# A change to a kernel

A Trainium2 kernel in Tile for eight cores. Each change is traced through the code before it is run; then its result is given, and at the end why.

## The inputs

From the reference program:

~~~python
D_MODEL = 1024
BATCH = 1
SEQ = 512
DEPTH = 1
N_HEADS = 8
HEAD_DIM = 64
V_DIM = 2 * HEAD_DIM
QK_WIDTH = N_HEADS * 2 * HEAD_DIM
ATTN_WIDTH = N_HEADS * V_DIM
Q_BLOCK = 128
SSM_WIDTH = D_MODEL // 2
SSM_GROUP = 16
SSM_GROUPS = SSM_WIDTH // SSM_GROUP
SSM_STATE = 64
DT_MIN = 1e-3
DT_MAX = 1e-1
D_FF = 4 * D_MODEL
N_BUCKETS = 32
MAX_DISTANCE = 128
EPS = 1e-6
IN_WIDTH = 2 * QK_WIDTH + ATTN_WIDTH + SSM_WIDTH + 2 * D_MODEL
SPLITS = [QK_WIDTH, 2 * QK_WIDTH, 2 * QK_WIDTH + ATTN_WIDTH,
          2 * QK_WIDTH + ATTN_WIDTH + SSM_WIDTH,
          2 * QK_WIDTH + ATTN_WIDTH + SSM_WIDTH + D_MODEL]
kernel_name = 'hybrid_diffattn_s5_gated_block'
~~~

The reference program's inputs, by name, type and shape, before any split over the cores:

~~~text
x: bfloat16 [1, 512, 1024]
g_mix: bfloat16 [1, 1024]
w_in: bfloat16 [1, 1024, 5632]
lambda_q1: bfloat16 [1, 64]
lambda_k1: bfloat16 [1, 64]
lambda_q2: bfloat16 [1, 64]
lambda_k2: bfloat16 [1, 64]
subln_g: bfloat16 [1, 128]
rel_bias: bfloat16 [32, 8]
ssm_a_re: bfloat16 [1, 32, 64]
ssm_a_im: bfloat16 [1, 32, 64]
ssm_log_dt: bfloat16 [1, 32]
ssm_b_re: bfloat16 [1, 32, 64, 16]
ssm_b_im: bfloat16 [1, 32, 64, 16]
ssm_c_re: bfloat16 [1, 32, 16, 64]
ssm_c_im: bfloat16 [1, 32, 16, 64]
ssm_d: bfloat16 [1, 512]
w_glu: bfloat16 [1, 512, 2048]
w_out: bfloat16 [1, 1024, 1024]
g_mlp: bfloat16 [1, 1024]
w1: bfloat16 [1, 1024, 4096]
w2: bfloat16 [1, 4096, 1024]
g_final: bfloat16 [1024]
~~~

## The kernel

This version passes the check below.

~~~python
import math
import ml_dtypes
import numpy as np
import concourse.bass as bass
from concourse import mybir
from concourse.masks import make_identity
AX = ("core_a", "core_b", "hbm")
BF = mybir.dt.bfloat16
F32 = mybir.dt.float32
FP16 = mybir.dt.float16
ACT = mybir.ActivationFunctionType
ALU = mybir.AluOpType
XAX = mybir.AxisListType.X
GROUPS = [list(range(8))]
EPS = 1e-6
NEG = -1e30
TWO_PI = 2.0 * math.pi
C1 = 6.28125
C2 = TWO_PI - C1
MAGIC = 12582912.0
def input_shard_spec():
    return {
        "rel_bias": (None, AX),
        "ssm_a_re": (None, AX, None),
        "ssm_a_im": (None, AX, None),
        "ssm_log_dt": (None, AX),
        "ssm_b_re": (None, AX, None, None),
        "ssm_b_im": (None, AX, None, None),
        "ssm_c_re": (None, AX, None, None),
        "ssm_c_im": (None, AX, None, None),
        "ssm_d": (None, AX),
        "w1": (None, None, AX),
        "w2": (None, AX, None),
    }
def _bucket_onehot():
    n = np.arange(384)
    rel = 255 - n
    r = np.maximum(rel, 0)
    large = 16 + (
        np.log(np.maximum(r, 1).astype(np.float32) / np.float32(16))
        / np.float32(math.log(128 / 16))
        * np.float32(16)
    ).astype(np.int32)
    large = np.minimum(large, 31)
    b = np.where(r < 16, r, large)
    oh = np.zeros((33, 384), np.float32)
    for i in range(384):
        if rel[i] >= 0:
            oh[b[i], i] = 1.0
        else:
            oh[32, i] = 1.0
    return oh.astype(ml_dtypes.bfloat16)
def _f32_consts():
    p = np.arange(128)
    c = np.zeros((128, 264), np.float32)
    c[:, 0:4] = [1, 2, 3, 4]
    c[:, 4:132] = 4 * np.arange(128)[None, :]
    c[:, 132:260] = ((p[:, None] // 8) == (p[None, :] // 8)) / 1024.0
    c[:, 260] = p // 64 == 0
    c[:, 261] = p // 64 == 1
    c[:, 262] = (p // 16) % 2 == 0
    c[:, 263] = (p // 16) % 2 == 1
    return c
def _sel_consts():
    p = np.arange(128)
    s = np.zeros((128, 8, 128), np.float32)
    for m in range(8):
        s[p, m, (p % 16) * 8 + m] = 1.0
    return s.reshape(128, 1024).astype(ml_dtypes.bfloat16)
def kernel(tc, ins, outs):
    nc = tc.nc
    out = outs[0]
    V, S, P, T, SP = nc.vector, nc.scalar, nc.gpsimd, nc.tensor, nc.sync
    oh_d = nc.inline_tensor(_bucket_onehot(), name="bucket_onehot")
    cf_d = nc.inline_tensor(_f32_consts(), name="f32_consts")
    sel_d = nc.inline_tensor(_sel_consts(), name="sel_consts")
    scr = nc.dram_tensor("toeplitz_scratch", [128, 384], BF)
    with (
        tc.sbuf_pool(name="sb", bufs=1) as sb,
        tc.sbuf_pool(name="wk", bufs=4) as wk,
        tc.psum_pool(name="ps", bufs=4) as ps,
        tc.psum_pool(name="ps2", bufs=2) as ps2,
    ):
        def bank(name, dtype=F32):
            return ps.tile([128, 512 if dtype == F32 else 1024], dtype, name=name, tag="bank")
        def pair(name):
            return ps2.tile([128, 2, 512], F32, name=name, tag="sps")
        def tile(shape, dtype, name):
            return sb.tile(shape, dtype, name=name)
        zero = tile([128, 512], BF, "zero")
        V.memset(zero[:], 0.0)
        ident = tile([128, 128], BF, "ident")
        make_identity(nc, ident[:])
        x_sb = tile([128, 4, 1024], BF, "x_sb")
        xv = ins["x"][0].rearrange("(n p) d -> p n d", p=128)
        prow = tile([1, 768], BF, "prow")
        ldt4 = tile([1, 4], BF, "ldt4")
        gm8 = tile([8, 128], BF, "gm8")
        SP.dma_start(out=x_sb[:, 0, :], in_=xv[:, 0, :])
        SP.dma_start(out=ldt4[:], in_=ins["ssm_log_dt"][:, :])
        SP.dma_start(out=prow[:, 256:512], in_=ins["ssm_a_im"][0].rearrange("g p -> (g p)").unsqueeze(0))
        SP.dma_start(out=x_sb[:, 1, :], in_=xv[:, 1, :])
        SP.dma_start(out=prow[:, 0:256], in_=ins["ssm_a_re"][0].rearrange("g p -> (g p)").unsqueeze(0))
        SP.dma_start(out=gm8[:], in_=ins["g_mix"][0].rearrange("(k p) -> k p", p=128))
        SP.dma_start(out=x_sb[:, 2, :], in_=xv[:, 2, :])
        SP.dma_start(out=x_sb[:, 3, :], in_=xv[:, 3, :])
        pid = SP.partition_id()
        w_in = ins["w_in"][0].rearrange("(k p) c -> p k c", p=128)
        def load_cols(name, base, width):
            t = tile([128, 8, width], BF, name)
            SP.dma_start(out=t[:], in_=w_in[:, :, bass.ds(pid * width + base, width)])
            return t
        wu = load_cols("wu", 3072, 64)
        wq = load_cols("wq", 0, 128)
        wkk = load_cols("wkk", 1024, 128)
        rb = tile([33, 1], BF, "rb")
        V.memset(rb[32:33, :], NEG)
        SP.dma_start(out=rb[0:32, :], in_=ins["rel_bias"][:, :])
        oh = tile([33, 384], BF, "oh")
        SP.dma_start(out=oh[:], in_=oh_d[:, :])
        wvg = tile([128, 8, 3, 128], BF, "wvg")
        for j, base in enumerate((2048, 3584, 4608)):
            SP.dma_start(out=wvg[:, :, j, :], in_=w_in[:, :, bass.ds(pid * 128 + base, 128)])
        lamr = tile([1, 4, 64], BF, "lamr")
        for j, nm_ in enumerate(["lambda_q1", "lambda_k1", "lambda_q2", "lambda_k2"]):
            SP.dma_start(out=lamr[:, j, :], in_=ins[nm_][:, :])
        dcol = tile([64, 1], BF, "dcol")
        SP.dma_start(out=dcol[:], in_=ins["ssm_d"][0].unsqueeze(1))
        sublg = tile([128, 128], BF, "sublg")
        SP.dma_start(out=sublg[:], in_=ins["subln_g"][0].partition_broadcast(128))
        gl8 = tile([16, 128], BF, "gl8")
        SP.dma_start(out=gl8[0:8, :], in_=ins["g_mlp"][0].rearrange("(k p) -> k p", p=128))
        gf8 = tile([8, 128], BF, "gf8")
        SP.dma_start(out=gf8[:], in_=ins["g_final"].rearrange("(k p) -> k p", p=128))
        cf = tile([128, 264], F32, "cf")
        P.dma_start(out=cf[:], in_=cf_d[:, :])
        b_sb = tile([128, 2, 2, 16], BF, "b_sb")
        c_sb = tile([64, 2, 64], BF, "c_sb")
        for j, bn in enumerate(["ssm_b_re", "ssm_b_im"]):
            P.dma_start(out=b_sb[:, j, :, :], in_=ins[bn][0].rearrange("(t g) p h -> (g p) t h", t=2))
        identf = tile([128, 128], F32, "identf")
        make_identity(nc, identf[:])
        for j, cn in enumerate(["ssm_c_re", "ssm_c_im"]):
            P.dma_start(out=c_sb[:, j, :], in_=ins[cn][0].rearrange("g h p -> (g h) p"))
        wglu = tile([128, 4, 2, 128], BF, "wglu")
        wglu_v = ins["w_glu"][0].rearrange("(r g h) c -> r h g c", r=8, g=4)
        for hf in range(2):
            for r in range(8):
                SP.dma_start(
                    out=wglu[r * 16:(r + 1) * 16, :, hf, :],
                    in_=wglu_v[r, :, :, bass.ds(pid * 128 + hf * 1024, 128)],
                )
        wout = tile([128, 8, 1024], BF, "wout")
        SP.dma_start(out=wout[:], in_=ins["w_out"][0].rearrange("(r c) d -> c r d", c=128))
        xo64 = tile([128, 1024], BF, "xo64")
        SP.dma_start(out=xo64[0:64, :], in_=ins["x"][0][bass.ds(pid * 64, 64), :])
        w1 = tile([128, 8, 512], BF, "w1")
        SP.dma_start(out=w1[:], in_=ins["w1"][0].rearrange("(k p) c -> p k c", p=128))
        w2 = tile([128, 4, 1024], BF, "w2")
        SP.dma_start(out=w2[:], in_=ins["w2"][0].rearrange("(k p) c -> p k c", p=128))
        sel = tile([128, 8, 128], BF, "sel")
        SP.dma_start(out=sel[:], in_=sel_d[:, :].rearrange("p (i t) -> p i t", i=8))
        one_f = tile([1, 128], F32, "one_f")
        V.memset(one_f[:], 1.0)
        one_b = tile([1, 1], BF, "one_b")
        V.memset(one_b[:], 1.0)
        epsc = tile([128, 1], F32, "epsc")
        V.memset(epsc[:], EPS)
        mhalf = tile([128, 4], F32, "mhalf")
        V.memset(mhalf[:], -0.5)
        dummy = tile([128, 1], F32, "dummy")
        lr = tile([128, 2, 5], F32, "lr")
        li = tile([128, 2, 5], F32, "li")
        V.memset(lr[:], 1.0)
        V.memset(li[:], 0.0)
        bs = tile([128, 2, 8, 64], BF, "bs")
        V.memset(bs[:], 0.0)
        cl = tile([128, 2, 2, 4, 64], BF, "cl")
        dmask = tile([128, 2, 128], F32, "dmask")
        xs = tile([128, 2, 2, 129], BF, "xs")
        P.memset(xs[:, :, :, 0:1], 0.0)
        P.memset(dmask[:], 1.0)
        P.memset(dmask[:, :, 0:1], 0.0)
        P.memset(cl[:], 0.0)
        P.memset(xo64[64:128, :], 0.0)
        def rsqrt(dst, src, n):
            V.tensor_scalar(dst, src, EPS, None, op0=ALU.add)
            P.tensor_tensor(dst, dst, mhalf[:, 0:n], op=ALU.pow)
        pre = pair("pre")
        for i in range(4):
            T.matmul(pre[:, 0, :], zero[:, 0:128], zero[:], start=True, stop=True)
        V.tensor_copy(
            prow[:, 512:768].rearrange("o (g p) -> o g p", g=4),
            ldt4[:].unsqueeze(2).broadcast_to([1, 4, 64]),
        )
        ssq = tile([128, 4], F32, "ssq")
        x2b = tile([128, 4, 1032], BF, "x2b")
        parts = [x_sb[:, i, :] for i in range(4)]
        for n in range(3):
            S.activation(x2b[:, n, 0:1024], x_sb[:, n, :], ACT.Square, scale=1.0 / 32.0, accum_out=ssq[:, n:n + 1])
        pts = [bank(f"pt{kk}", BF) for kk in range(4)]
        def xpose(n):
            for k in range(8):
                T.transpose(
                    pts[k // 2][:, (k % 2) * 512 + n * 128:(k % 2) * 512 + (n + 1) * 128],
                    x_sb[:, n, k * 128:(k + 1) * 128], ident[:],
                )
        xpose(0)
        xpose(1)
        xpose(2)
        prm = pre[:, 1, :]
        for j in range(6):
            T.matmul(prm[:, 16 + j:17 + j], prow[:, j * 128:(j + 1) * 128], one_b[:], start=True, stop=True)
        T.matmul(prm[:, 0:8], gm8[:], ident[0:8, 0:8], start=True, stop=True)
        xpose(3)
        pcol = tile([128, 3, 2], F32, "pcol")
        V.tensor_copy(pcol[:], prm[:, 16:22].rearrange("p (a t) -> p a t", a=3))
        gcol = tile([128, 8], F32, "gcol")
        V.tensor_copy(gcol[:], prm[:, 0:8])
        dt = tile([128, 2], F32, "dt")
        S.activation(dt[:], pcol[:, 2, :], ACT.Exp)
        V.scalar_tensor_tensor(
            x2b[:, 3, 0:1024], x_sb[:, 3, :], 1.0 / 1024.0, x_sb[:, 3, :], op0=ALU.mult, op1=ALU.mult,
            accum_out=ssq[:, 3:4],
        )
        rstd = tile([128, 4], F32, "rstd")
        rsqrt(rstd[:], ssq[:], 4)
        ar, ai = pcol[:, 0, :], pcol[:, 1, :]
        ard = tile([128, 2], F32, "ard")
        V.tensor_tensor(ard[:], ar, dt[:], op=ALU.mult)
        earg = tile([128, 2, 4], F32, "earg")
        V.tensor_tensor(
            earg[:], cf[:, 0:4].unsqueeze(1).broadcast_to([128, 2, 4]),
            ard[:].unsqueeze(2).broadcast_to([128, 2, 4]), op=ALU.mult,
        )
        mag = tile([128, 2, 4], F32, "mag")
        S.activation(mag[:], earg[:], ACT.Exp)
        S.activation(dummy[:], epsc[:], ACT.Sin)
        xgT = tile([128, 8, 512], BF, "xgT")
        def xg_v(k):
            V.tensor_scalar(
                xgT[:, k, :], pts[k // 2][:, (k % 2) * 512:(k % 2 + 1) * 512], gcol[:, k:k + 1], None, op0=ALU.mult
            )
        def xg_s(k):
            S.activation(
                xgT[:, k, :], pts[k // 2][:, (k % 2) * 512:(k % 2 + 1) * 512], ACT.Copy, scale=gcol[:, k:k + 1]
            )
        th = tile([128, 2], F32, "th")
        V.tensor_tensor(th[:], ai, dt[:], op=ALU.mult)
        kr = tile([128, 2], F32, "kr")
        V.tensor_scalar(kr[:], th[:], 1.0 / TWO_PI, MAGIC, op0=ALU.mult, op1=ALU.add)
        V.tensor_scalar(kr[:], kr[:], MAGIC, None, op0=ALU.subtract)
        V.scalar_tensor_tensor(th[:], kr[:], -C1, th[:], op0=ALU.mult, op1=ALU.add)
        V.scalar_tensor_tensor(th[:], kr[:], -C2, th[:], op0=ALU.mult, op1=ALU.add)
        V.tensor_scalar(th[:], th[:], 1.0 / TWO_PI, None, op0=ALU.mult)
        xg_v(0)
        xg_s(1)
        thb = th[:].unsqueeze(2)
        ans = tile([128, 2, 2, 4], F32, "ans")
        V.tensor_tensor(
            ans[:, :, 0, :], cf[:, 0:4].unsqueeze(1).broadcast_to([128, 2, 4]), thb.broadcast_to([128, 2, 4]),
            op=ALU.mult,
        )
        V.tensor_scalar(ans[:, :, 1, :], ans[:, :, 0, :], 0.25, None, op0=ALU.add)
        ansk = tile([128, 2, 2, 4], F32, "ansk")
        V.tensor_scalar(ansk[:], ans[:], MAGIC, MAGIC, op0=ALU.add, op1=ALU.subtract)
        V.tensor_tensor(ans[:], ans[:], ansk[:], op=ALU.subtract)
        scs = tile([128, 2, 2, 4], F32, "scs")
        S.activation(scs[:], ans[:], ACT.Sin, scale=TWO_PI)
        ang = tile([128, 2, 2, 128], F32, "ang")
        P.tensor_tensor(
            ang[:, :, 0, :], cf[:, 4:132].unsqueeze(1).broadcast_to([128, 2, 128]),
            thb.broadcast_to([128, 2, 128]), op=ALU.mult,
        )
        xg_v(2)
        xg_s(3)
        xg_v(4)
        rrep = tile([128, 4, 128], F32, "rrep")
        V.tensor_copy(rrep[:], rstd[:].unsqueeze(2).broadcast_to([128, 4, 128]))
        xg_v(5)
        xg_s(6)
        xg_v(7)
        pu = bank("pu")
        pq = bank("pq")
        rps = pair("rps")
        for k in range(8):
            T.matmul(pu[0:64, :], wu[:, k, :], xgT[:, k, :], start=(k == 0), stop=(k == 7))
            T.matmul(pq[:], wq[:, k, :], xgT[:, k, :], start=(k == 0), stop=(k == 7))
            if k == 4:
                for n in range(4):
                    T.transpose(rps[:, 0, n * 128:(n + 1) * 128], rrep[:, n, :], identf[:])
        rbc = tile([128, 512], F32, "rbc")
        S.copy(rbc[:], rps[:, 0, :])
        V.tensor_tensor(lr[:, :, 1:5], mag[:], scs[:, :, 1, :], op=ALU.mult)
        V.tensor_tensor(li[:, :, 1:5], mag[:], scs[:, :, 0, :], op=ALU.mult)
        den = tile([128, 2], F32, "den")
        tmp2 = tile([128, 2], F32, "tmp2")
        V.tensor_tensor(den[:], ar, ar, op=ALU.mult)
        V.tensor_tensor(tmp2[:], ai, ai, op=ALU.mult)
        V.tensor_tensor(den[:], den[:], tmp2[:], op=ALU.add)
        V.reciprocal(den[:], den[:])
        nr = tile([128, 2], F32, "nr")
        V.tensor_scalar(nr[:], lr[:, :, 1], -1.0, None, op0=ALU.add)
        ni = li[:, :, 1]
        cr = tile([128, 2], F32, "cr")
        ci = tile([128, 2], F32, "ci")
        tmp3 = tile([128, 2], F32, "tmp3")
        tmp4 = tile([128, 2], F32, "tmp4")
        V.tensor_tensor(cr[:], nr[:], ar, op=ALU.mult)
        V.tensor_tensor(tmp4[:], ni, ai, op=ALU.mult)
        V.tensor_tensor(ci[:], ni, ar, op=ALU.mult)
        V.tensor_tensor(tmp3[:], nr[:], ai, op=ALU.mult)
        V.tensor_tensor(cr[:], cr[:], tmp4[:], op=ALU.add)
        V.tensor_tensor(ci[:], ci[:], tmp3[:], op=ALU.subtract)
        V.tensor_tensor(cr[:], cr[:], den[:], op=ALU.mult)
        V.tensor_tensor(ci[:], ci[:], den[:], op=ALU.mult)
        cer = tile([128, 2, 4], F32, "cer")
        cei = tile([128, 2, 4], F32, "cei")
        tm4 = tile([128, 2, 4], F32, "tm4")
        tm5 = tile([128, 2, 4], F32, "tm5")
        crb = cr[:].unsqueeze(2).broadcast_to([128, 2, 4])
        cib = ci[:].unsqueeze(2).broadcast_to([128, 2, 4])
        V.tensor_tensor(cer[:], lr[:, :, 0:4], crb, op=ALU.mult)
        V.tensor_tensor(tm4[:], li[:, :, 0:4], cib, op=ALU.mult)
        V.tensor_tensor(cei[:], lr[:, :, 0:4], cib, op=ALU.mult)
        V.tensor_tensor(tm5[:], li[:, :, 0:4], crb, op=ALU.mult)
        V.tensor_tensor(cer[:], cer[:], tm4[:], op=ALU.subtract)
        V.tensor_tensor(cei[:], cei[:], tm5[:], op=ALU.add)
        bl = tile([128, 2, 2, 4, 16], F32, "bl")
        bt0 = tile([128, 2, 4, 16], F32, "bt0")
        bt1 = tile([128, 2, 4, 16], F32, "bt1")
        bt2 = tile([128, 2, 4, 16], F32, "bt2")
        bt3 = tile([128, 2, 4, 16], F32, "bt3")
        def bcB(j):
            return b_sb[:, j, :, :].unsqueeze(2).broadcast_to([128, 2, 4, 16])
        def bcE(t_):
            return t_[:].unsqueeze(3).broadcast_to([128, 2, 4, 16])
        P.tensor_tensor(bt1[:], bcE(cei), bcB(1), op=ALU.mult)
        V.tensor_tensor(bt0[:], bcE(cer), bcB(0), op=ALU.mult)
        V.tensor_tensor(bt2[:], bcE(cer), bcB(1), op=ALU.mult)
        V.tensor_tensor(bt3[:], bcE(cei), bcB(0), op=ALU.mult)
        V.tensor_tensor(bl[:, :, 1, :, :], bt2[:], bt3[:], op=ALU.add)
        V.tensor_tensor(bl[:, :, 0, :, :], bt0[:], bt1[:], op=ALU.subtract)
        msk = cf[:, 260:262].unsqueeze(1).unsqueeze(3).broadcast_to([128, 8, 2, 16])
        for t in range(2):
            V.tensor_tensor(
                bs[:, t, :, t * 32:(t + 1) * 32].rearrange("p a (g h) -> p a g h", g=2),
                bl[:, t, :, :, :].rearrange("p r e h -> p (r e) h").unsqueeze(2).broadcast_to([128, 8, 2, 16]),
                msk, op=ALU.mult,
            )
        uT = tile([64, 512], BF, "uT")
        V.tensor_tensor(uT[:], pu[0:64, :], rbc[0:64, :], op=ALU.mult)
        u4 = uT[:].rearrange("p (c j) -> p j c", j=4)
        P.tensor_scalar(ang[:, :, 1, :], ang[:, :, 0, :], 0.25, None, op0=ALU.add)
        dec = tile([128, 2, 2, 128], F32, "dec")
        for t in range(2):
            S.activation(dec[:, t, :, :], dmask[:], ACT.Copy, scale=mag[:, t, 3:4])
        cz = tile([64, 2, 128], BF, "cz")
        for g in range(2):
            S.activation(cz[:, :, g * 64:(g + 1) * 64], c_sb[:], ACT.Copy, scale=cf[0:64, 262 + g:263 + g])
        pkk = bank("pkk")
        for k in range(8):
            T.matmul(pkk[:], wkk[:, k, :], xgT[:, k, :], start=(k == 0), stop=(k == 7))
        pcz = bank("pcz", BF)
        for ri in range(2):
            T.transpose(pcz[:, ri * 64:(ri + 1) * 64], cz[:, ri, :], ident[0:64, 0:64])
        ct = tile([128, 2, 64], F32, "ct")
        S.copy(ct[:], pcz[:, 0:128].rearrange("p (r c) -> p r c", r=2))
        angk = tile([128, 2, 2, 128], F32, "angk")
        V.tensor_scalar(angk[:], ang[:], MAGIC, MAGIC, op0=ALU.add, op1=ALU.subtract)
        V.tensor_tensor(ang[:], ang[:], angk[:], op=ALU.subtract)
        sc = tile([128, 2, 2, 128], F32, "sc")
        S.activation(sc[:], ang[:], ACT.Sin, scale=TWO_PI)
        blT = tile([64, 2, 8, 128], BF, "blT")
        for t in range(2):
            pb = bank("pb", BF)
            for q in range(8):
                T.transpose(pb[0:64, q * 128:(q + 1) * 128], bs[:, t, q, :], ident[:])
            if t == 0:
                V.tensor_copy(blT[:, t, :, :], pb[0:64, :].rearrange("p (q s) -> p q s", q=8))
            else:
                S.copy(blT[:, t, :, :], pb[0:64, :].rearrange("p (q s) -> p q s", q=8))
        ct0 = tile([128, 2, 64], BF, "ct0")
        S.copy(ct0[:, 0, :], pcz[:, 0:64])
        S.mul(ct0[:, 1, :], pcz[:, 64:128], -1.0)
        qT = tile([128, 512], FP16, "qT")
        V.scalar_tensor_tensor(qT[:], pq[:], 0.125, rbc[:], op0=ALU.mult, op1=ALU.mult)
        rbb = tile([33, 128], BF, "rbb")
        P.tensor_copy(rbb[:], rb[:].broadcast_to([33, 128]))
        pv = pair("pv")
        T.matmul(pv[:, 0, 0:384], rbb[:], oh[:], start=True, stop=True)
        vrow = tile([128, 384], BF, "vrow")
        S.copy(vrow[:], pv[:, 0, 0:384])
        bt = tile([128, 512], BF, "bt")
        SP.dma_start(out=scr[:, :], in_=vrow[:])
        skew = bass.AP(tensor=scr, offset=127, ap=[[383, 128], [1, 256]])
        SP.dma_start(out=bt[:, 256:512], in_=skew)
        P.tensor_copy(bt[:, 0:256], vrow[:, 0:1].broadcast_to([128, 256]))
        psS = bank("psS")
        for t in range(2):
            for ri in range(2):
                o = (t * 2 + ri) * 128
                for j in range(4):
                    T.matmul(psS[:, o:o + 128], blT[:, t, ri * 4 + 3 - j, :], u4[:, j, :], start=(j == 0), stop=(j == 3))
        c1 = tile([128, 2, 4, 32], F32, "c1")
        c2 = tile([128, 2, 4, 32], F32, "c2")
        c3 = tile([128, 2, 4, 32], F32, "c3")
        c4 = tile([128, 2, 4, 32], F32, "c4")
        def bcC(ri):
            return ct[:, ri, :].rearrange("p (t c) -> p t c", t=2).unsqueeze(2).broadcast_to([128, 2, 4, 32])
        def bcL(t_):
            return t_[:, :, 1:5].unsqueeze(3).broadcast_to([128, 2, 4, 32])
        P.tensor_tensor(c1[:], bcC(0), bcL(lr), op=ALU.mult)
        P.tensor_tensor(c2[:], bcC(1), bcL(li), op=ALU.mult)
        scb = tile([128, 2, 2, 128], BF, "scb")
        S.copy(scb[:], sc[:])
        kT = tile([128, 512], FP16, "kT")
        V.tensor_tensor(kT[:], pkk[:], rbc[:], op=ALU.mult)
        sview = psS[:].rearrange("p (t r c) -> p t r c", t=2, r=2)
        cosb = sc[:, :, 1, :].unsqueeze(2).broadcast_to([128, 2, 2, 128])
        sinb = sc[:, :, 0, :].unsqueeze(2).broadcast_to([128, 2, 2, 128])
        p1 = tile([128, 2, 2, 128], F32, "p1")
        p2 = tile([128, 2, 2, 128], F32, "p2")
        V.tensor_tensor(p1[:], sview, cosb, op=ALU.mult)
        V.tensor_tensor(p2[:], sview, sinb, op=ALU.mult)
        rr = tile([128, 2, 2, 128], F32, "rr")
        P.tensor_tensor(rr[:, :, 1, :], p1[:, :, 1, :], p2[:, :, 0, :], op=ALU.subtract)
        V.tensor_tensor(rr[:, :, 0, :], p1[:, :, 0, :], p2[:, :, 1, :], op=ALU.add)
        P.tensor_tensor(c3[:], bcC(0), bcL(li), op=ALU.mult)
        P.tensor_tensor(c4[:], bcC(1), bcL(lr), op=ALU.mult)
        for t in range(2):
            P.tensor_tensor(cl[:, t, 0, :, t * 32:(t + 1) * 32], c1[:, t, :, :], c2[:, t, :, :], op=ALU.subtract)
        pk = bank("pk")
        for m in range(4):
            for t in range(2):
                for ri in range(2):
                    T.matmul(
                        pk[0:64, m * 64 + t * 32:m * 64 + (t + 1) * 32],
                        bs[:, t, ri * 4 + m, :], ct0[:, ri, t * 32:(t + 1) * 32],
                        start=(ri == 0), stop=(ri == 1),
                    )
        km = tile([64, 4, 64], BF, "km")
        dcf = tile([64, 1], F32, "dcf")
        P.tensor_copy(dcf[:], dcol[:])
        S.copy(km[:, 1:4, :], pk[0:64, 64:256].rearrange("p (m c) -> p m c", m=3))
        V.scalar_tensor_tensor(
            km[:, 0, :], identf[0:64, 0:64], dcf[:], pk[0:64, 0:64], op0=ALU.mult, op1=ALU.add
        )
        v_sb = tile([128, 4, 128], BF, "v_sb")
        tg = tile([128, 4, 2, 128], BF, "tg")
        rhalf = tile([128, 4], F32, "rhalf")
        V.tensor_scalar(rhalf[:], rstd[:], 0.5, None, op0=ALU.mult)
        def vgates(n):
            pvg = bank("pvg")
            for k in range(8):
                T.matmul(
                    pvg[:, 0:384], xgT[:, k, n * 128:(n + 1) * 128],
                    wvg[:, k, :, :].rearrange("p a c -> p (a c)"), start=(k == 0), stop=(k == 7),
                )
            S.activation(v_sb[:, n, :], pvg[:, 0:128], ACT.Copy, scale=rstd[:, n:n + 1])
            S.activation(
                tg[:, n, :, :], pvg[:, 128:384].rearrange("p (a c) -> p a c", a=2), ACT.Tanh, scale=rhalf[:, n:n + 1]
            )
        mixT = tile([128, 512], BF, "mixT")
        gyA = tile([128, 8, 256], BF, "gyA")
        ga2 = tile([128, 4, 128], BF, "ga2")
        gs8 = tile([128, 4, 128], BF, "gs8")
        def glu(i):
            pz = bank("pz")
            for g in range(4):
                a = (i // 2) * 4 + g
                T.matmul(
                    pz[:, 0:256], gyA[:, a, (i % 2) * 128:(i % 2 + 1) * 128],
                    wglu[:, g, :, :].rearrange("p a c -> p (a c)"), start=(g == 0), stop=(g == 3),
                )
            tz = wk.tile([128, 128], BF, name="tz")
            S.activation(tz[:], pz[:, 128:256], ACT.Tanh, scale=0.25)
            gz = wk.tile([128, 128], BF, name="gz")
            V.scalar_tensor_tensor(gz[:], tz[:], 1.0, pz[:, 0:128], op0=ALU.add, op1=ALU.mult)
            gz2 = tile([128, 128], BF, f"gz2_{i}")
            P.tensor_tensor(gz2[:], gz[:], gs8[:, i, :], op=ALU.mult)
            return gz2
        def scores(i):
            W = (i + 1) * 128
            sps = pair("sps")
            for m in range(2):
                T.matmul(sps[:, m, 0:W], ident[:], bt[:, 512 - W:512], start=True, stop=False)
            for m in range(2):
                T.matmul(
                    sps[:, m, 0:W], qT[m * 64:(m + 1) * 64, i * 128:(i + 1) * 128], kT[m * 64:(m + 1) * 64, 0:W],
                    start=False, stop=True,
                )
            nm = wk.tile([128, 2], F32, name="nm")
            V.tensor_reduce(nm[:], sps[:, :, 0:W], axis=XAX, op=ALU.max, negate=True)
            e_sb = wk.tile([128, 2, 512], BF, name="e_sb")
            l_sb = wk.tile([128, 2], F32, name="l_sb")
            for m in range(2):
                S.activation(
                    e_sb[:, m, 0:W], sps[:, m, 0:W], ACT.Exp, bias=nm[:, m:m + 1], accum_out=l_sb[:, m:m + 1]
                )
            return e_sb, l_sb
        def weights(i, e_sb, l_sb):
            W = (i + 1) * 128
            rl = wk.tile([128, 1], F32, name="rl")
            V.reciprocal(rl[:], l_sb[:, 1:2])
            cfac = wk.tile([128, 1], F32, name="cfac")
            V.scalar_tensor_tensor(cfac[:], l_sb[:, 0:1], rl[:], nlam[:], op0=ALU.mult, op1=ALU.mult)
            w_sb = wk.tile([128, 512], BF, name="w_sb", tag="w_sb")
            V.scalar_tensor_tensor(
                w_sb[:, 0:W], e_sb[:, 1, 0:W], cfac[:], e_sb[:, 0, 0:W], op0=ALU.mult, op1=ALU.add
            )
            epsl = wk.tile([128, 1], F32, name="epsl")
            V.scalar_tensor_tensor(epsl[:], l_sb[:, 0:1], EPS, l_sb[:, 0:1], op0=ALU.mult, op1=ALU.mult)
            pw = bank("pw", BF)
            for b in range(i + 1):
                T.transpose(pw[:, b * 128:(b + 1) * 128], w_sb[:, b * 128:(b + 1) * 128], ident[:])
            wT = wk.tile([128, 512], BF, name="wT")
            S.copy(wT[:, 0:W], pw[:, 0:W])
            po = bank("po")
            for b in range(i + 1):
                T.matmul(po[:, 0:128], wT[:, b * 128:(b + 1) * 128], v_sb[:, b, :], start=(b == 0), stop=(b == i))
            osq = wk.tile([128, 128], BF, name="osq")
            oss = wk.tile([128, 1], F32, name="oss")
            S.activation(osq[:], po[:, 0:128], ACT.Square, scale=128.0 ** -0.5, accum_out=oss[:])
            V.tensor_tensor(oss[:], oss[:], epsl[:], op=ALU.add)
            ors = wk.tile([128, 1], F32, name="ors")
            P.tensor_tensor(ors[:], oss[:], mhalf[:, 0:1], op=ALU.pow)
            return po, ors
        def mix(i, po, ors, gz2):
            ma = wk.tile([128, 128], BF, name="ma")
            V.scalar_tensor_tensor(ma[:], po[:, 0:128], ors[:], ga2[:, i, :], op0=ALU.mult, op1=ALU.mult)
            mx = wk.tile([128, 128], BF, name="mx")
            P.tensor_tensor(mx[:], ma[:], gz2[:], op=ALU.add)
            pm = bank("pm", BF)
            T.transpose(pm[:, 0:128], mx[:], ident[:])
            S.copy(mixT[:, i * 128:(i + 1) * 128], pm[:, 0:128])
        def lambda_col():
            lp = tile([1, 2, 64], F32, "lp")
            lr4 = lamr[:].rearrange("o (a b) d -> o a b d", a=2)
            V.tensor_tensor(lp[:], lr4[:, :, 0, :], lr4[:, :, 1, :], op=ALU.mult)
            ls = tile([1, 2], F32, "ls")
            V.tensor_reduce(ls[:], lp[:], axis=XAX, op=ALU.add)
            S.activation(ls[:], ls[:], ACT.Exp)
            lam = tile([1, 1], F32, "lam")
            V.tensor_tensor(lam[:], ls[:, 1:2], ls[:, 0:1], op=ALU.subtract)
            V.tensor_scalar(lam[:], lam[:], -0.2, None, op0=ALU.add)
            plam = bank("plam")
            T.matmul(plam[:, 0:1], one_f[:], lam[:], start=True, stop=True)
            T.matmul(plam[:, 8:16], gl8[0:8, :], ident[0:8, 0:8], start=True, stop=True)
            V.tensor_copy(nlam[:], plam[:, 0:1])
            V.tensor_copy(glcol[:], plam[:, 8:16])
        nlam = tile([128, 1], F32, "nlam")
        glcol = tile([128, 8], F32, "glcol")
        sg4 = tile([128, 128], BF, "sg4")
        P.tensor_scalar(sg4[:], sublg[:], 0.4, None, op0=ALU.mult)
        es, os_, gz2s = {}, {}, {}
        vgates(0)
        es[3] = scores(3)
        rs = tile([128, 2, 2, 128], BF, "rs")
        V.tensor_tensor_scan(
            rs[:].rearrange("p t r c -> p (t r c)"), dec[:].rearrange("p t r c -> p (t r c)"),
            rr[:].rearrange("p t r c -> p (t r c)"), 0.0, op0=ALU.mult, op1=ALU.add,
        )
        for t in range(2):
            V.scalar_tensor_tensor(
                cl[:, t, 1, :, t * 32:(t + 1) * 32], c3[:, t, :, :], -1.0, c4[:, t, :, :],
                op0=ALU.mult, op1=ALU.subtract,
            )
        t1 = tile([128, 2, 2, 128], BF, "t1")
        t2 = tile([128, 2, 2, 128], BF, "t2")
        V.tensor_tensor(t1[:], rs[:], scb[:, :, 1, :].unsqueeze(2).broadcast_to([128, 2, 2, 128]), op=ALU.mult)
        V.tensor_tensor(t2[:], rs[:], scb[:, :, 0, :].unsqueeze(2).broadcast_to([128, 2, 2, 128]), op=ALU.mult)
        V.tensor_tensor(xs[:, :, 0, 1:129], t1[:, :, 0, :], t2[:, :, 1, :], op=ALU.subtract)
        V.tensor_tensor(xs[:, :, 1, 1:129], t1[:, :, 1, :], t2[:, :, 0, :], op=ALU.add)
        es[2] = scores(2)
        py = bank("py")
        yv = py[:, 0:256].rearrange("p (c j) -> p j c", j=4)
        for hf in range(2):
            o = hf * 64
            first = True
            for j in range(4):
                for i in range(j + 1):
                    T.matmul(
                        yv[o:o + 64, j, :], km[:, j - i, :], u4[:, i, o:o + 64],
                        start=first, stop=False, skip_group_check=True,
                    )
                    first = False
        for hf in range(2):
            o = hf * 64
            for j in range(4):
                for t in range(2):
                    for ri in range(2):
                        T.matmul(
                            yv[o:o + 64, j, :], cl[:, t, ri, j, :], xs[:, t, ri, o:o + 64],
                            start=False, stop=(t == 1 and ri == 1), skip_group_check=True,
                        )
        ysb = tile([128, 256], F32, "ysb")
        y2 = tile([128, 256], F32, "y2")
        S.activation(y2[:], py[:, 0:256], ACT.Square, scale=math.sqrt(0.044715))
        S.copy(ysb[:], py[:, 0:256])
        V.scalar_tensor_tensor(y2[:], y2[:], 1.0, ysb[:], op0=ALU.add, op1=ALU.mult)
        yth = tile([128, 256], F32, "yth")
        S.activation(yth[:], y2[:], ACT.Tanh, scale=math.sqrt(2.0 / math.pi))
        lambda_col()
        gy = tile([128, 256], BF, "gy")
        V.scalar_tensor_tensor(gy[:], yth[:], 1.0, ysb[:], op0=ALU.add, op1=ALU.mult)
        mixR = tile([128, 8, 64], BF, "mixR")
        P.memset(x2b[:], 0.0)
        with tc.collective(replica_groups=GROUPS, shared_outs=[gyA[:], mixR[:]], sems=2) as cc:
            inc = cc.remote_dma_broadcast_einops(
                gyA[:], gy[:], remote_sem=cc.sems[0], repeat="R (a h) t -> S (R h) a t", sizes={"h": 16}
            )
            vgates(1)
            vgates(2)
            vgates(3)
            os_[3] = weights(3, *es[3])
            es[1] = scores(1)
            V.scalar_tensor_tensor(
                ga2[:], tg[:, :, 0, :], 1.0, sg4[:].unsqueeze(1).broadcast_to([128, 4, 128]),
                op0=ALU.add, op1=ALU.mult,
            )
            V.tensor_scalar(gs8[:], tg[:, :, 1, :], 0.125, 0.125, op0=ALU.mult, op1=ALU.add)
            os_[2] = weights(2, *es[2])
            es[0] = scores(0)
            cc.wait_inc(cc.sems[0], inc, acquire=[gyA[:]])
            gz2s[3] = glu(3)
            os_[1] = weights(1, *es[1])
            gz2s[2] = glu(2)
            os_[0] = weights(0, *es[0])
            gz2s[1] = glu(1)
            mix(3, *os_[3], gz2s[3])
            gz2s[0] = glu(0)
            mix(2, *os_[2], gz2s[2])
            mix(1, *os_[1], gz2s[1])
            mix(0, *os_[0], gz2s[0])
            inc = cc.remote_dma_broadcast_einops(
                mixR[:], mixT[:], remote_sem=cc.sems[1], rearrange="R p (S f) -> S p R f"
            )
            cc.wait_inc(cc.sems[1], inc, acquire=[mixR[:]])
        x2g = [tile([128, 4, 64], BF, f"x2g{h}") for h in range(2)]
        h2 = [tile([128, 8, 4, 64], BF, f"h2{h}") for h in range(2)]
        x2n = tile([128, 4, 128], F32, "x2n")
        r2 = tile([128, 4], F32, "r2")
        fo = [tile([128, 128], BF, f"fo{j}") for j in range(4)]
        fall = [tile([128, 8, 128], BF, f"fall{j}") for j in range(4)]
        precv = [tile([128, 1024], BF, f"precv{i}") for i in range(4)]
        ov = out[0].rearrange("(r j t) (m f) -> j (t m) r f", r=8, j=4, f=128)
        gfin = tile([128, 128], F32, "gfin")
        e8 = tile([8, 16, 8], BF, "e8")
        with tc.collective(
            replica_groups=GROUPS, shared_outs=[t_[:] for t_ in h2 + precv + fall], sems=10
        ) as cc:
            for h in range(2):
                px = bank("px")
                for m in range(4 * h, 4 * h + 4):
                    o = (m % 4) * 64
                    for r in range(8):
                        T.matmul(px[:, o:o + 64], wout[:, r, m * 128:(m + 1) * 128], mixR[:, r, :],
                                 start=(r == 0), stop=False)
                    T.matmul(px[:, o:o + 64], xo64[:, m * 128:(m + 1) * 128], ident[:, 0:64],
                             start=False, stop=True)
                V.tensor_tensor(
                    x2g[h][:], px[:, 0:256].rearrange("p (m f) -> p m f", m=4),
                    glcol[:, 4 * h:4 * h + 4].unsqueeze(2).broadcast_to([128, 4, 64]), op=ALU.mult,
                )
                for j in range(4):
                    S.copy(
                        x2b[:, j, :].rearrange("p (m x) -> p m x", x=129)[:, 4 * h:4 * h + 4, 0:128:8],
                        px[:, 0:256].rearrange("p (m j t) -> p m j t", m=4, j=4)[:, :, j, :],
                    )
                inc = cc.remote_dma_broadcast_einops(
                    h2[h][:], x2g[h][:], remote_sem=cc.sems[h], repeat="R p m f -> S p R m f"
                )
                cc.wait_inc(cc.sems[h], inc, acquire=[h2[h][:]])
            pn = pair("pn")
            for j in range(4):
                for m in range(8):
                    T.matmul(pn[:, 0, j * 128:(j + 1) * 128], x2b[:, j, m * 128:(m + 1) * 128], ident[:],
                             start=(m == 0), stop=(m == 7))
            V.tensor_copy(x2n[:], pn[:, 0, :].rearrange("p (j f) -> p j f", j=4))
            s2 = tile([128, 4], F32, "s2")
            for j in range(4):
                sq2 = wk.tile([128, 128], BF, name="sq2", tag="osq")
                S.activation(sq2[:], x2n[:, j, :], ACT.Square, accum_out=s2[:, j:j + 1])
            S.activation(dummy[:], epsc[:], ACT.Sqrt)
            hT = tile([128, 4, 512], BF, "hT")
            phs = [bank(f"ph{t4}") for t4 in range(4)]
            for h in range(2):
                for t4 in range(4):
                    for m in range(4):
                        T.matmul(phs[t4][:].rearrange("p (r f) -> p r f", r=8),
                                 w1[:, 4 * h + m, t4 * 128:(t4 + 1) * 128], h2[h][:, :, m, :],
                                 start=(h == 0 and m == 0), stop=(h == 1 and m == 3))
                    if h == 1:
                        hr = wk.tile([128, 512], BF, name="hr", tag="w_sb")
                        S.activation(hr[:], phs[t4][:], ACT.Relu)
                        hrv = hr[:].rearrange("p (r i f) -> p r i f", r=8, i=4)
                        V.tensor_tensor(
                            hT[:, t4, :].rearrange("p (i r f) -> p r i f", i=4, r=8), hrv, hrv, op=ALU.mult
                        )
                if h == 0:
                    T.matmul(pn[:, 1, 0:4], cf[:, 132:260], s2[:], start=True, stop=True)
                    V.tensor_scalar(r2[:], pn[:, 1, 0:4], EPS, None, op0=ALU.add)
                    V.reciprocal(r2[:], r2[:])
                    V.tensor_copy(e8[:], ident[0:8, 0:8].unsqueeze(1).broadcast_to([8, 16, 8]))
                    T.matmul(pn[:, 1, 8:136], e8[:].rearrange("p t m -> p (t m)"), gf8[:], start=True, stop=True)
                    V.tensor_copy(gfin[:], pn[:, 1, 8:136])
            def w2_half(i, hf):
                pw2 = bank("pw2")
                for t4 in range(4):
                    T.matmul(pw2[:], hT[:, t4, i * 128:(i + 1) * 128], w2[:, t4, hf * 512:(hf + 1) * 512],
                             start=(t4 == 0), stop=(t4 == 3))
                if hf == 0:
                    S.copy(parts[i][:, 0:512], pw2[:])
                else:
                    V.tensor_copy(parts[i][:, 512:768], pw2[:, 0:256])
                    S.copy(parts[i][:, 768:1024], pw2[:, 256:512])
            def send(i):
                inc = cc.remote_dma_broadcast_einops(
                    precv[i][:], parts[i], remote_sem=cc.sems[2 + i], rearrange="R (S p) f -> S (R p) f"
                )
                cc.wait_inc(cc.sems[2 + i], inc, acquire=[precv[i][:]])
            fin = {}
            def finish_a(j):
                pf = pair("pf")
                for m in range(8):
                    T.matmul(pf[:, 0, 0:128], sel[:, m, :], precv[j][:, m * 128:(m + 1) * 128],
                             start=(m == 0), stop=(m == 7))
                x3 = wk.tile([128, 128], F32, name="x3")
                V.scalar_tensor_tensor(x3[:], pf[:, 0, 0:128], r2[:, j:j + 1], x2n[:, j, :], op0=ALU.mult, op1=ALU.add)
                sq3 = wk.tile([128, 128], BF, name="sq3", tag="osq")
                s3 = wk.tile([128, 1], F32, name="s3")
                S.activation(sq3[:], x3[:], ACT.Square, accum_out=s3[:])
                fin[j] = pf, x3, s3
            def finish_b(j):
                pf, x3, s3 = fin[j]
                T.matmul(pf[:, 1, 0:1], cf[:, 132:260], s3[:], start=True, stop=True)
                r3 = wk.tile([128, 1], F32, name="r3")
                S.activation(r3[:], pf[:, 1, 0:1], ACT.Sqrt, bias=epsc[:])
                V.reciprocal(r3[:], r3[:])
                V.scalar_tensor_tensor(fo[j][:], x3[:], r3[:], gfin[:], op0=ALU.mult, op1=ALU.mult)
                inc = cc.remote_dma_broadcast_einops(
                    fall[j][:], fo[j][:], remote_sem=cc.sems[6 + j], repeat="R p f -> S p R f"
                )
                cc.wait_inc(cc.sems[6 + j], inc, acquire=[fall[j][:]])
                SP.dma_start(out=ov[j], in_=fall[j][:])
            w2_half(0, 0)
            w2_half(0, 1)
            send(0)
            w2_half(1, 0)
            w2_half(1, 1)
            send(1)
            w2_half(2, 0)
            finish_a(0)
            w2_half(2, 1)
            send(2)
            finish_b(0)
            w2_half(3, 0)
            finish_a(1)
            w2_half(3, 1)
            send(3)
            finish_b(1)
            finish_a(2)
            finish_b(2)
            finish_a(3)
            finish_b(3)
~~~

## The check

Each version is built for the chip and then run in the instruction-level simulator with its race detector on. The run must end, and the outputs must be finite and agree with the reference within bounds. A version can fail by a data race, a semaphore race, a deadlock, NaN or inf, wrong values, a read of memory that it has not written, or a refusal by the build. The simulator fills memory that was never written with NaN and refuses most reads of bytes that still belong to an earlier tile. Tile gives a tile its slot at its first write; tiles of one tag take their slots in the order in which the code first writes them, while other ready work may be reordered; a deadlock over slots is found when the kernel is built.

## Change 1, to the kernel above

~~~diff
--- before.py
+++ after.py
@@ -9,6 +9,7 @@
 F32 = mybir.dt.float32
 FP16 = mybir.dt.float16
 ACT = mybir.ActivationFunctionType
+ET = mybir.EngineType
 ALU = mybir.AluOpType
 XAX = mybir.AxisListType.X
 GROUPS = [list(range(8))]
@@ -80,6 +81,7 @@
         tc.sbuf_pool(name="wk", bufs=4) as wk,
         tc.psum_pool(name="ps", bufs=4) as ps,
         tc.psum_pool(name="ps2", bufs=2) as ps2,
+        tc.manual_schedule(engines={ET.PE, ET.Activation, ET.DVE, ET.Pool, ET.SP}),
     ):
         def bank(name, dtype=F32):
             return ps.tile([128, 512 if dtype == F32 else 1024], dtype, name=name, tag="bank")
~~~

### Trace

1. The diff, in order.
 - Hunk 1 adds the alias `ET = mybir.EngineType`, which touches no buffer.
 - Hunk 2 adds `tc.manual_schedule(engines={ET.PE, ET.Activation, ET.DVE, ET.Pool, ET.SP})` as the last context of the `with`. No tile, shape, index, tag or semaphore changes. It names all five engines, so it touches the issue order of every instruction below. The Trainium skill does not say what this context does. Its name and argument read as: the listed engines keep the written order and the scheduler no longer reorders them.

2. Are values or hazards altered? Operands and dependencies are as before, and semaphores are still derived from tile accesses. Every data dependency points from an earlier line to a later one, so written order satisfies all of them. What can point forward is a slot: a new tile of a tag waits for the last access of an old one, and that access may stand later in the code. The pools need a run by hand.

3. Tag `sps`, 2 slots. `pre` is last read by `gcol`, `rps` by `rbc`, and `pv` by `vrow`, each before the second pair after it is written. Scores 3, 2, 1, 0 each finish with the two `ACT.Exp` reads inside `scores`. `pn` is last read by `V.tensor_copy(gfin[:], ...)`, before `finish_a(0)`. `pf` of 0 ends in `finish_b(0)`, before `finish_a(1)`. At most two pairs are live, so written order serves this tag.

4. Tag `bank`, 4 slots, first half.
 - `pts` takes four, all read by `xg_v(7)` before `pu`.
 - Then come `pu`, `pq`, `pkk`, `pcz`. `pu` is freed by `uT`, written before `pkk`, so `pb` of t=0 finds a slot.
 - `pb` of t=1 comes while `pq`, `pkk` and `pcz` are live. It takes the slot freed by `V.tensor_copy(blT[:, t, :, :], ...)` of t=0, an earlier line.
 - `psS` comes after `qT` and `ct0`, which free `pq` and `pcz`.
 - `pk`, `pvg` of 0, `py` and `plam` are each read within a few lines.

5. Tag `bank` in the first collective. `vgates(1..3)` are read by S within the function. In `weights`, `pw` is freed by `S.copy(wT[:, 0:W], pw[:, 0:W])`, ahead of the write of `po`. But `po` is returned, and its last reader is `V.scalar_tensor_tensor(ma[:], po[:, 0:128], ...)` in `mix`. Live count in written order:
 - `weights(3)`: po3, 1 live.
 - `weights(2)`: po2, 2 live.
 - `glu(3)`: pz makes 3, back to 2 after `gz`.
 - `weights(1)`: pw makes 3 and goes; po1, 3 live.
 - `glu(2)`: pz is the fourth; `gz` frees it.
 - `weights(0)`: pw is the fourth and goes; po0 takes that slot, 4 live.
 - `glu(1)`: pz is a fifth tile.

6. Can `pz` of `glu(1)` get a slot? Only po3, po2, po1 and po0 hold the four, and each is freed only by its `ma`. The code reads `gz2s[1] = glu(1)` and then `mix(3, *os_[3], gz2s[3])`, so the first `ma` is after `glu(1)`. On V the written order is `gz` of `glu(1)`, then `ma` of `mix(3)`. `gz` reads `pz[:, 0:128]` and needs the PE matmuls of `glu(1)`. Those need a slot, which needs `ma`, which stands behind `gz` on V. The skill states that the VectorE queue is strict FIFO, so nothing lets `ma` past. The cycle is closed: pz slot, ma, gz, pz.

7. Why did the earlier version get through? With free ordering, `ma` of `mix(3)` needs only po3, `ors` and `ga2`, all ready, so V may run it ahead of `gz` of `glu(1)`. The new context removes that freedom on DVE.

8. Remaining places. `glu(0)` after `mix(3)` would have a slot. In the second collective `px` is read before the next one, the four `ph` banks are read by the `Relu` lines before `pw2`, and each `pw2` is emptied within `w2_half`. Tags `e_sb`, `l_sb` and `osq` have 4 slots for their users.

9. The one fault is the slot cycle at `glu(1)`, certain in written order and found when the kernel is built, ahead of any run. What remains uncertain is whether the context fixes order strictly. The forecast is a deadlock.

Verdict before the run: it deadlocks (chance of passing: 9 in 100).

### Result

The version deadlocked.

~~~text
concourse.bass_interp.DeadlockException: Deadlock detected!
Tile pz_822 (needed by I-823, InstMatmult from kernel.py::474) is waiting for a slot of tag 'bank' of pool 'ps' (bufs=4); all of that tag's slots are held by po_698, po_736, po_782, po_814.
If the tiles on a line above must be live at the same time, raise bufs= for their tag or give some of them another tag.
Core 0, ins I-824, InstMatmult from kernel.py::474 deadlocked waiting for instruction I-823, InstMatmult from kernel.py::474 to start in instruction I-824
Core 0, ins I-825, InstMatmult from kernel.py::474 deadlocked waiting for instruction I-824, InstMatmult from kernel.py::474 to start in instruction I-825
Core 0, ins I-828, InstActivation from kernel.py::479 deadlocked waiting for instruction I-826, InstMatmult from kernel.py::474 to complete in instruction I-828
Core 0, ins I-830, InstTensorScalarPtr from kernel.py::481 deadlocked waiting for instruction I-828, InstActivation from kernel.py::479 to complete in instruction I-830
Core 0, ins I-830, InstTensorScalarPtr from kernel.py::481 deadlocked waiting for instruction I-826, InstMatmult from kernel.py::474 to complete in instruction I-830
Core 0, ins I-832, InstTensorTensor from kernel.py::483 deadlocked waiting for instruction I-830, InstTensorScalarPtr from kernel.py::481 to complete in instruction I-832
Core 0, ins I-834, InstTensorScalarPtr from kernel.py::533 deadlocked waiting for instruction I-830, InstTensorScalarPtr from kernel.py::481 to start in instruction I-834
Core 0, ins I-836, InstTensorTensor from kernel.py::535 deadlocked waiting for instruction I-834, InstTensorScalarPtr from kernel.py::533 to complete in instruction I-836
Core 0, ins I-836, InstTensorTensor from kernel.py::535 deadlocked waiting f
~~~

## Trying a fix

Step 6 holds: `pz_822` is the `pz` of `glu(1)`, wanted by I-823; `po_698` to `po_814` are its four outputs; I-834 is the `ma` behind I-830, the `gz`. The repair must free one `po` first, so `mix(3)` moves ahead of `glu(1)`.

~~~diff
--- before.py
+++ after.py
@@ -630,6 +630,6 @@
             gz2s[2] = glu(2)
             os_[0] = weights(0, *es[0])
+            mix(3, *os_[3], gz2s[3])
             gz2s[1] = glu(1)
-            mix(3, *os_[3], gz2s[3])
             gz2s[0] = glu(0)
             mix(2, *os_[2], gz2s[2])
~~~

`mix(3)` needs only the outputs of `weights(3)` and `glu(3)`, both written earlier. Its `ma` frees one bank, `pm` takes it and `S.copy` empties it, leaving three live. `pz` of `glu(1)` is then the fourth and goes; `glu(0)` finds the same. No operand changes and all five engines stay in written order. The remaining risk is a second cycle, in the collectives' sends or a later tag, which the first one hid. Chance of passing: 88 in 100.

The patched version passed the check.

The run confirms that `mix(3)` ahead of `glu(1)` cures the deadlock with all five engines still listed; the patched version was not run on a chip. The swap puts the transpose of `mix(3)` ahead of the matmuls of `glu(1)` on TensorE. The forecast's "needs only" omits `ga2[:, i, :]` and `ident`, written earlier. The four `po` tiles are the outputs of the four `weights` calls, not of `glu(1)`. The "must" in the repair's sentence is too strong: another tag for `pz` was untested.

## Why change 1 failed

The rule, from the code and the message: in fixed order, wherever a tag's slots are all held, some instruction that frees one must be able to run without waiting, itself or through what stands ahead of it on any engine, for the tile requesting the slot. A release that can run before the request is safe. Before the change the same lines passed because free scheduling could order the `ma` of `mix(3)` before the `gz` of `glu(1)`.

On a chip. The build stops while the instructions are being ordered, so no program exists and nothing reaches a chip.

The trace in hindsight. Steps 5 and 6 decided the case, and their count and cycle hold. One reason in step 6 does not: the VectorE queue is strict FIFO before the change too, and what bars `ma` from going ahead is the fixed order in which the build places the instructions. Step 1's reading of `manual_schedule`, and step 7, rested on a context whose code is not printed. The message's wait for `gz` to start supports both for DVE. The patched version passed, so no second fault lay behind the first.

To carry over. When a change fixes engine order on a kernel that relied on reordering, count live tiles per tag in written order, and check that, wherever a tag's slots are all held, a release can run without waiting, on any engine, for the tile that requests the slot.
